# A change to a kernel

A Trainium2 kernel in Tile. Each change is traced through the code before it is run; then its result is given, and at the end why.

## The inputs

From the reference program:

~~~python
D_MODEL = 1024
BATCH = 1
SEQ = 512
DEPTH = 2
GRID_W = 64
CTX_LEN = 256
Q_BLOCK = 128
ROPE_THETA = 10000.0
NORM_EPS = 1e-6
NEG_INF = -1e30
MLA_HEADS = 4
MLA_NOPE = 64
MLA_ROPE = 32
MLA_V = 64
MLA_Q_RANK = 256
MLA_KV_RANK = 128
DIFF_HEADS = 4
DIFF_D = 32
NA_HEADS = 4
NA_D = 64
NA_ROWS = 8
NA_COLS = 16
NA_QCOLS = 16
NA_BAND = 2 * NA_COLS
GQA_HEADS = 4
GQA_KV_HEADS = 2
GQA_D = 64
D_FF = 2816
CONV_W = 3
MIX_SPLITS = (
    MLA_Q_RANK, MLA_KV_RANK, MLA_ROPE,
    DIFF_HEADS * 2 * DIFF_D, DIFF_HEADS * 2 * DIFF_D, DIFF_HEADS * 2 * DIFF_D,
    NA_HEADS * NA_D, NA_HEADS * NA_D, NA_HEADS * NA_D,
    GQA_HEADS * GQA_D, GQA_KV_HEADS * GQA_D, GQA_KV_HEADS * GQA_D,
)
IN_COLS = sum(MIX_SPLITS)
MIX_WIDTH = MLA_HEADS * MLA_V + DIFF_HEADS * 2 * DIFF_D + NA_HEADS * NA_D + GQA_HEADS * GQA_D
kernel_name = 'hybrid_parallel_head_dit_block'
~~~

The reference program's inputs, by name, type and shape:

~~~text
x: float32 [1, 512, 1024]
c: float32 [1, 1024]
ctx: float32 [1, 256, 1024]
c_ctx: float32 [1024]
w_mod: float32 [2, 1024, 6144]
b_mod: float32 [2, 6144]
g_mix: float32 [2, 1024]
w_in: float32 [2, 1024, 2464]
w_out: float32 [2, 1024, 1024]
mla_q_a_g: float32 [2, 256]
mla_w_uq: float32 [2, 256, 384]
mla_kv_a_g: float32 [2, 128]
mla_w_ukv: float32 [2, 128, 512]
mla_q_g: float32 [2, 96]
mla_k_g: float32 [2, 96]
diff_q_g: float32 [2, 32]
diff_k_g: float32 [2, 32]
diff_lq1: float32 [2, 32]
diff_lk1: float32 [2, 32]
diff_lq2: float32 [2, 32]
diff_lk2: float32 [2, 32]
diff_subln_g: float32 [2, 64]
na_q_g: float32 [2, 64]
na_k_g: float32 [2, 64]
na_rpb: float32 [2, 4, 15, 31]
gqa_q_g: float32 [2, 64]
gqa_k_g: float32 [2, 64]
g_ffn: float32 [2, 1024]
w_up: float32 [2, 1024, 5632]
conv_w: float32 [2, 3, 5632]
conv_b: float32 [2, 5632]
w_down: float32 [2, 2816, 1024]
~~~

## The kernel

This version passes the check below.

~~~python
import math
from contextlib import ExitStack
import numpy as np
import concourse.bass as bass
import concourse.tile as tile
from concourse import mybir
from concourse.masks import make_identity
F32 = mybir.dt.float32
F32R = mybir.dt.float32r
AF = mybir.ActivationFunctionType
ALU = mybir.AluOpType
AX = mybir.AxisListType.X
PSUM = bass.MemoryType.PSUM
DRAM = bass.MemoryType.DRAM
P = 128
DM = 1024
NF = 8
TL = 512
TC = 256
T = 768
DEPTH = 2
DFF = 2816
NFF = 22
EPS = 1e-6
GRID = 64
O_CQ, O_CKV, O_KR = 0, 256, 384
O_DQ, O_DK, O_DV = 416, 672, 928
O_NQ, O_NK, O_NV = 1184, 1440, 1696
O_GQ, O_GK, O_GV = 1952, 2208, 2336
G_QA, G_KVA, G_MQ, G_MK = 0, 256, 384, 480
G_DQ, G_DK, G_NQ, G_NK, G_GQ, G_GK = 576, 608, 640, 704, 768, 832
G_LQ1, G_LK1, G_LQ2, G_LK2 = 896, 928, 960, 992
G_TOT = 1024
SC_MLA = 96 ** -0.5
SC_DIFF = 32 ** -0.5
SC_64 = 64 ** -0.5
BAND = (0, 8, 24, 32)
BCLS = (0, 1, 1, 2)
class Gen:
    def __init__(self, it, total):
        self.it, self.total, self.done, self.alive = it, float(total), 0.0, True
    def step(self):
        try:
            self.done += next(self.it) or 0.0
        except StopIteration:
            self.alive = False
    @property
    def frac(self):
        return self.done / self.total
def drain(it):
    for _ in it:
        pass
def weave(*streams):
    gs = [Gen(it, tot) for it, tot in streams]
    while True:
        live = [g for g in gs if g.alive]
        if not live:
            return
        min(live, key=lambda g: g.frac).step()
class Kern:
    def __init__(self, ctx, tc, ins, out):
        self.tc, self.nc, self.i, self.out = tc, tc.nc, ins, out
        self.n = 0
        pool = lambda **k: ctx.enter_context(tc.tile_pool(**k))
        self.cp = pool(name="cp", bufs=1)
        self.big = pool(name="big", bufs=1)
        self.ps = pool(name="ps", bufs=2, space=PSUM)
        self.dr = pool(name="dr", bufs=1, space=DRAM)
        self.dbg = {}
    BUFS = dict(a3=30, w4=13, p3=4, tm=8, tq=30, st=16, pw=3)
    def t(self, tag, shape, dt=F32):
        self.n += 1
        return self.big.tile(shape, dt, tag=tag, name=f"{tag}_{self.n}", bufs=self.BUFS[tag])
    def a3(self, dt=F32):
        return self.t("a3", [P, T], dt)
    def w4(self, dt=F32):
        return self.t("w4", [P, 1024], dt)
    def p3(self, dt=F32):
        return self.t("p3", [P, T], dt)
    def tm(self, dt=F32):
        return self.t("tm", [P, 256], dt)
    def tq(self):
        return self.t("tq", [P, P], F32)
    def st(self, n=16):
        return self.t("st", [P, 16], F32)[:, :n]
    def psum(self, tag, n=512):
        self.n += 1
        bufs = {"s": 2, "pt": 2, "o": 1, "acc": 1}[tag]
        return self.ps.tile([P, 1024 if tag == "s" else 512], F32, tag=tag, name=f"{tag}_{self.n}", bufs=bufs)
    def const(self, name, shape, dt=F32):
        return self.cp.tile(shape, dt, tag=name, name=name)
    def load(self, dst, src):
        self.nc.sync.dma_start(dst, src)
    def split(self, src, hi, lo, hi_eng="act", lo_eng="dve"):
        nc = self.nc
        if hi_eng == "act":
            nc.scalar.activation(hi, src, AF.Copy)
        elif hi_eng == "pool":
            nc.gpsimd.tensor_scalar(hi, src, 1.0, 0.0, op0=ALU.mult, op1=ALU.add)
        else:
            nc.vector.tensor_copy(hi, src)
        e = nc.vector if lo_eng == "dve" else nc.gpsimd
        e.tensor_tensor(lo, src, hi.bitcast(F32), op=ALU.subtract)
    def mm(self, out, lhsT, rhs, start, stop):
        self.nc.tensor.matmul(out, lhsT=lhsT, rhs=rhs, start=start, stop=stop)
    def mm3(self, out, lh, ll, rh, rl, start, stop):
        self.mm(out, lh, rh, start, False)
        self.mm(out, lh, rl, False, False)
        self.mm(out, ll, rh, False, stop)
    def tr(self, out, in_):
        k = in_.shape[0]
        self.nc.tensor.transpose(out, in_, self.ident[:k, :k])
    def rstd(self, ms_sum, inv_n, n):
        nc = self.nc
        m = self.st(n)
        nc.gpsimd.tensor_scalar(m, ms_sum, inv_n, EPS, op0=ALU.mult, op1=ALU.add)
        r = self.st(n)
        nc.gpsimd.tensor_tensor(r, m, self.mhalf[:, :n], op=ALU.pow)
        return r
    def setup(self):
        nc, i = self.nc, self.i
        self.ident = self.const("ident", [P, P])
        make_identity(nc, self.ident)
        self.ones = self.const("ones", [P, 1])
        nc.vector.memset(self.ones, 1.0)
        self.mhalf = self.const("mhalf", [P, 16])
        nc.vector.memset(self.mhalf, -0.5)
        self.pv = self.const("pv", [P, 256])
        self.cv = self.const("cv", [P, 4, 2, 44])
        rows = self.tm()
        self.load(rows, i["prow"])
        pt = self.psum("pt")
        for j in range(2):
            self.tr(pt[:, j * P:(j + 1) * P], rows[:, j * P:(j + 1) * P])
        nc.vector.tensor_copy(self.pv, pt[:, :256])
        cr = self.t("p3", [P, 3, P])
        self.load(cr, i["crow"])
        pt = self.psum("pt")
        for j in range(3):
            self.tr(pt[:, j * P:(j + 1) * P], cr[:, j, :])
        nc.vector.tensor_copy(self.cv.rearrange("p a b c -> p (a b c)"), pt[:, :352])
        self.sc = self.const("sc", [P, 8, 32])
        nc.vector.memset(self.sc, 0.0)
        nc.scalar.activation(self.sc[:, :, 0:2], self.pv[:, 130:146].rearrange("p (s k) -> p k s", s=2), AF.Silu)
        self.mT = [self.const(f"mT{l}", [P, 48, 2]) for l in range(DEPTH)]
        self.aA = [self.const(f"aA{l}", [P, 2, 8, 2]) for l in range(DEPTH)]
        self.xd = self.dr.tile([8, P, T], F32, name="xd")
        self.md = self.dr.tile([8, P, T], F32, name="md")
        self.tabs()
    def tabs(self):
        c = self.const
        self.gqa = c("g_kva", [P, 384])
        self.t_mqn = c("t_mqn", [P, 96])
        self.t_mkt = c("t_mkt", [P, 32])
        self.t_naq = c("t_naq", [P, 64])
        self.t_ctx = c("t_ctx", [P, 2, 96])
        self.t_rp = c("t_rp", [P, 2, 2, 4, 128])
        self.nlam = c("nlam", [P, 1])
    def load_x(self):
        nc = self.nc
        src = []
        for t in (4, 5, 0, 1, 2, 3):
            w = self.w4()
            self.load(w, self.i["x"][t * P:(t + 1) * P, :] if t < 4 else self.i["ctx"][(t - 4) * P:(t - 3) * P, :])
            src.append((t, w))
        src = dict(src)
        self.x = [self.a3() for _ in range(NF)]
        for c0, ts in ((TL, (4, 5)), (0, (0, 1)), (256, (2, 3))):
            for f in range(0, NF, 2):
                pt = self.psum("pt")
                for b in range(2):
                    for k, t in enumerate(ts):
                        self.tr(pt[:, b * 256 + k * P:b * 256 + (k + 1) * P], src[t][:, (f + b) * P:(f + b + 1) * P])
                nc.vector.tensor_copy(self.x[f][:, c0:c0 + 256], pt[:, 0:256])
                nc.scalar.activation(self.x[f + 1][:, c0:c0 + 256], pt[:, 256:512], AF.Copy)
    def mod(self, l, sc):
        nc = self.nc
        acc = self.psum("acc")
        w = self.i["w_mod"][l]
        for k in range(8):
            pcs = []
            for h in range(2):
                t = self.w4()
                self.load(t, w[k * P:(k + 1) * P, sc * 2048 + h * 1024:sc * 2048 + (h + 1) * 1024])
                pcs.append(t)
            for j in range(4):
                nc.tensor.matmul(acc[32 * j:32 * j + 32, :], lhsT=self.sc[:, k, :],
                                 rhs=pcs[j // 2][:, (j % 2) * 512:(j % 2 + 1) * 512],
                                 start=(k == 0), stop=(k == 7), tile_position=(0, 32 * j))
        sb = self.p3()
        nc.scalar.activation(sb[:, :512], acc, AF.Copy)
        pt = self.psum("pt")
        for m in range(4):
            self.tr(pt[:, m * P:(m + 1) * P], sb[:, m * P:(m + 1) * P])
        v = pt.rearrange("p (m j i) -> p j m i", m=4, j=4)[:, :, :, 0:2]
        for j in range(4):
            o = sc * 16 + j * 4
            nc.vector.tensor_tensor(self.mT[l][:, o:o + 4, :], v[:, j], self.pv[:, l * 48 + o:l * 48 + o + 4].unsqueeze(2).to_broadcast([P, 4, 2]), op=ALU.add)
        for which, (need, part, go) in enumerate(((0, 1, 96), (2, 4, 112))):
            if sc == need:
                s = self.mT[l][:, part * 8:part * 8 + 8, :]
                g = self.pv[:, go + l * 8:go + l * 8 + 8].unsqueeze(2).to_broadcast([P, 8, 2])
                nc.vector.scalar_tensor_tensor(self.aA[l][:, which], in0=s, scalar=1.0, in1=g, op0=ALU.add, op1=ALU.mult)
        yield 7000
    def norm(self, l, which, groups, hh, hl):
        nc = self.nc
        sh = self.mT[l][:, which * 24:which * 24 + 8, :]
        a = self.aA[l][:, which]
        for c0, s in groups:
            sl = slice(c0, c0 + 256)
            acc = self.tm()
            nc.scalar.activation(acc, self.x[0][:, sl], AF.Square)
            for f in range(1, NF):
                q = self.tm()
                nc.scalar.activation(q, self.x[f][:, sl], AF.Square)
                nc.vector.tensor_tensor(acc, acc, q, op=ALU.add)
            pt = self.psum("pt")
            for k in range(2):
                nc.tensor.matmul(pt[:, k:k + 1], lhsT=acc[:, k * P:(k + 1) * P], rhs=self.ones, start=True, stop=True)
            ss = self.st(2)
            nc.vector.tensor_copy(ss, pt[:, 0:2])
            r = self.rstd(ss, 1.0 / DM, 2)
            pr = self.psum("pt")
            for k in range(2):
                self.tr(pr[:, k * P:(k + 1) * P], r[:, k:k + 1].to_broadcast([P, P]))
            for f in range(NF):
                u = self.tm()
                nc.vector.tensor_tensor(u, self.x[f][:, sl], pr[:, :256], op=ALU.mult)
                h = self.tm()
                nc.scalar.activation(h, u, AF.Identity, scale=a[:, f, s:s + 1], bias=sh[:, f, s:s + 1])
                self.split(h, hh[f][:, sl], hl[f][:, sl], hi_eng="pool")
    def make_tabs(self, l):
        nc = self.nc
        rope = self.w4()
        self.load(rope[:, :768], self.i["rope"])
        rope = rope[:, :768].rearrange("p (a t d) -> p a t d", a=2, t=4)
        g = self.w4()
        self.load(g, self.i["gains"][l].unsqueeze(0).to_broadcast([P, G_TOT]))
        e = nc.gpsimd
        e.tensor_copy(self.gqa, g[:, 0:384])
        mq, mk = g[:, G_MQ:G_MQ + 96], g[:, G_MK:G_MK + 96]
        self.stt_pool(self.t_mqn[:, :64], mq[:, :64], mk[:, :64], SC_MLA)
        e.tensor_scalar(self.t_mqn[:, 64:96], mq[:, 64:96], SC_MLA, 0.0, op0=ALU.mult, op1=ALU.add)
        e.tensor_copy(self.t_mkt, mk[:, 64:96])
        self.stt_pool(self.t_naq, g[:, G_NQ:G_NQ + 64], g[:, G_NK:G_NK + 64], SC_64)
        e.tensor_scalar(self.t_ctx[:, 0, 0:32], g[:, G_DQ:G_DQ + 32], SC_DIFF, 0.0, op0=ALU.mult, op1=ALU.add)
        e.tensor_scalar(self.t_ctx[:, 0, 32:96], g[:, G_GQ:G_GQ + 64], SC_64, 0.0, op0=ALU.mult, op1=ALU.add)
        e.tensor_copy(self.t_ctx[:, 1, 0:32], g[:, G_DK:G_DK + 32])
        e.tensor_copy(self.t_ctx[:, 1, 32:96], g[:, G_GK:G_GK + 64])
        bc = lambda ap, n: ap.unsqueeze(1).to_broadcast([P, 4, n])
        for qk in range(2):
            for cs in range(2):
                o = self.t_rp[:, qk, cs]
                tail = self.t_mqn[:, 64:96] if qk == 0 else self.t_mkt
                e.tensor_tensor(o[:, :, 0:32], rope[:, cs, :, 0:32], bc(tail, 32), op=ALU.mult)
                e.tensor_tensor(o[:, :, 32:64], rope[:, cs, :, 0:32], bc(self.t_ctx[:, qk, 0:32], 32), op=ALU.mult)
                e.tensor_tensor(o[:, :, 64:128], rope[:, cs, :, 32:96], bc(self.t_ctx[:, qk, 32:96], 64), op=ALU.mult)
        pr = self.st(2)
        tmp = self.tm()
        lq = g[:, G_LQ1:G_LQ1 + 128].rearrange("p (a b c) -> p a b c", a=2, b=2)
        nc.vector.tensor_tensor(tmp[:, :64].rearrange("p (a c) -> p a c", a=2), lq[:, :, 0], lq[:, :, 1], op=ALU.mult)
        nc.vector.tensor_reduce(out=pr, in_=tmp[:, :64].rearrange("p (a c) -> p a c", a=2), axis=AX, op=ALU.add)
        ex = self.st(2)
        nc.scalar.activation(ex, pr, AF.Exp)
        lam_init = 0.8 - 0.6 * math.exp(-0.3 * l)
        nc.vector.tensor_tensor(self.nlam, ex[:, 1:2], ex[:, 0:1], op=ALU.subtract)
        nc.vector.tensor_scalar_add(self.nlam, self.nlam, -lam_init)
    def stt_pool(self, out, a, b, scale):
        e = self.nc.gpsimd
        e.tensor_tensor(out, a, b, op=ALU.mult)
        e.tensor_scalar(out, out, scale, 0.0, op0=ALU.mult, op1=ALU.add)
    def wload(self, src, cols, hi_eng="pool", lo_eng="dve"):
        res = []
        for h in range(2):
            raw, hi, lo = self.w4(), self.w4(F32R), self.w4(F32R)
            v = lambda t: t[:, :4 * cols].rearrange("p (k c) -> p k c", k=4)
            self.load(v(raw), src[h * 512:(h + 1) * 512, :].rearrange("(k p) c -> p k c", p=P))
            self.split(raw[:, :4 * cols], hi[:, :4 * cols], lo[:, :4 * cols], hi_eng, lo_eng)
            res.append((v(hi), v(lo)))
        return res
    def proj_tile(self, w, t, cols, ps):
        sl = slice(t * P, (t + 1) * P)
        for k in range(NF):
            wh, wl = w[k // 4]
            self.mm3(ps, self.hh[k][:, sl], self.hl[k][:, sl], wh[:, k % 4, :cols], wl[:, k % 4, :cols], k == 0, k == NF - 1)
    def rms_heads(self, raw, src, H, d, extra=None):
        nc = self.nc
        sq = self.tm()
        n = H * d
        nc.scalar.activation(sq[:, :n], src, AF.Square)
        ss = self.st(H)
        nc.vector.tensor_reduce(out=ss, in_=sq[:, :n].rearrange("p (h d) -> p h d", h=H), axis=AX, op=ALU.add)
        return ss
    def scale_heads(self, out, in_, r, H, d):
        self.nc.vector.tensor_tensor(out, in_, r.unsqueeze(2).to_broadcast([P, H, d]), op=ALU.mult)
    def rope_pool(self, outs, v, tC, tS, H, d, tmp):
        e = self.nc.gpsimd
        bc = lambda ap: ap.unsqueeze(1).to_broadcast([P, H, d])
        e.tensor_tensor(tmp, v, bc(tS), op=ALU.mult)
        e.tensor_tensor(v, v, bc(tC), op=ALU.mult)
        sw = lambda ap: ap.rearrange("p h (a s e) -> p (h a) s e", a=2, s=2)
        h = H // len(outs)
        for i, o in enumerate(outs):
            g = slice(i * h, (i + 1) * h)
            e.tensor_tensor(sw(o), sw(v[:, g]), sw(tmp[:, g])[:, :, ::-1, :], op=ALU.add)
    def gain_pool(self, v, g, H, d):
        self.nc.gpsimd.tensor_tensor(v, v, g.unsqueeze(1).to_broadcast([P, H, d]), op=ALU.mult)
    def qk_chunk(self, w, H, d, kind, qk, tiles, outs):
        nc = self.nc
        n = H * d
        for t in tiles:
            ps = self.psum("acc")
            self.proj_tile(w, t, n, ps[:, :n])
            outs[t] = self.qk_finish(ps[:, :n], H, d, kind, qk, t)
            yield 2650
    def qk_finish(self, src, H, d, kind, qk, t):
        nc = self.nc
        n = H * d
        nh = n // P
        hp = H // nh
        raw = self.tm()
        nc.scalar.activation(raw[:, :n], src, AF.Copy)
        ss = self.rms_heads(raw, src, H, d)
        r = self.rstd(ss, 1.0 / d, H)
        v = raw[:, :n].rearrange("p (h d) -> p h d", h=H)
        res = [self.tq() for _ in range(nh)]
        o = [x.rearrange("p (h d) -> p h d", h=hp) for x in res]
        if kind == "na" and qk == 1:
            for i in range(nh):
                self.scale_heads(o[i], v[:, i * hp:(i + 1) * hp], r[:, i * hp:(i + 1) * hp], hp, d)
            return res
        self.scale_heads(v, v, r, H, d)
        if kind == "na" or t >= 4:
            co = {"diff": 0, "gqa": 32}.get(kind)
            g = self.t_naq if kind == "na" else self.t_ctx[:, qk, co:co + d]
            for i in range(nh):
                nc.gpsimd.tensor_tensor(o[i], v[:, i * hp:(i + 1) * hp], g.unsqueeze(1).to_broadcast([P, hp, d]), op=ALU.mult)
            return res
        ro = {"diff": 32, "gqa": 64}[kind]
        tmp = self.tm()
        self.rope_pool(o, v, self.t_rp[:, qk, 0, t, ro:ro + d], self.t_rp[:, qk, 1, t, ro:ro + d], H, d,
                       tmp[:, :n].rearrange("p (h d) -> p h d", h=H))
        return res
    def v_split4(self, dst, src):
        nc = self.nc
        s = src.rearrange("p (a b d) -> p a b d", a=2, b=2)
        hi, lo = dst[:, :, 0::3, :], dst[:, :, 1:3, :]
        for a in range(2):
            nc.scalar.activation(hi[:, a], s[:, a], AF.Copy)
            nc.vector.tensor_tensor(lo[:, a], s[:, a], hi[:, a].bitcast(F32), op=ALU.subtract)
    def v_chunk(self, w, outs):
        for t in range(6):
            ps = self.psum("acc")
            self.proj_tile(w, t, 256, ps[:, :256])
            if t % 2 == 0:
                vt = self.w4(F32R)
            d = vt[:, (t % 2) * 512:(t % 2 + 1) * 512].rearrange("p (a s d) -> p a s d", a=2, s=4)
            self.v_split4(d, ps[:, :256])
            outs[t] = d
            yield 2650
    def transpose_split(self, src, b, rows, hi, lo, perm=False):
        nc = self.nc
        lat = [t for t in src if t < 4]
        cx = [t for t in src if t >= 4]
        for ts in (lat, cx):
            if not ts:
                continue
            pt = self.psum("pt")
            for j, t in enumerate(ts):
                self.tr(pt[:rows, j * P:(j + 1) * P], src[t][b][:, :rows])
            n, o = len(ts) * P, ts[0] * P
            if perm and ts is lat:
                for j in range(4):
                    i_ = pt[:rows, :n].rearrange("p (r c) -> p r c", c=GRID)[:, :, 16 * j:16 * j + 16]
                    oh = hi[:rows, j * P:(j + 1) * P].rearrange("p (r c) -> p r c", c=16)
                    ol = lo[:rows, j * P:(j + 1) * P].rearrange("p (r c) -> p r c", c=16)
                    nc.scalar.activation(oh, i_, AF.Copy)
                    nc.vector.tensor_tensor(ol, i_, oh.bitcast(F32), op=ALU.subtract)
            else:
                nc.scalar.activation(hi[:rows, o:o + n], pt[:rows, :n], AF.Copy)
                nc.vector.tensor_tensor(lo[:rows, o:o + n], pt[:rows, :n], hi[:rows, o:o + n].bitcast(F32), op=ALU.subtract)
            yield 110 * len(ts)
    def move(self, dst, src):
        self.nc.sync.dma_start(dst.bitcast(F32), src.bitcast(F32))
    def softmax_tile(self, emit_s, nk, accs=True):
        nc = self.nc
        s = self.psum("s")
        emit_s(s)
        m = self.st(1)
        nc.vector.tensor_reduce(out=m, in_=s[:, :nk], axis=AX, op=ALU.max, negate=True)
        p = self.p3()
        l = self.st(1)
        nc.scalar.activation(p[:, :nk], s[:, :nk], AF.Exp, bias=m, accum_out=l)
        return p, l
    def finish(self, o, N, hb, mix, c0, rs, sub=None, perm_j=None, l_layer=0):
        nc = self.nc
        lb = 64 - hb
        u = self.tm()
        U = u[hb:hb + 64, :N]
        nc.scalar.activation(U, o[lb:lb + 64, :N], AF.Copy)
        nc.vector.tensor_tensor(U, U, o[hb:hb + 64, :N], op=ALU.add)
        nq = N // P
        if sub is not None:
            sq = self.tm()
            nc.scalar.activation(sq[hb:hb + 64, :N], U, AF.Square)
            pt = self.psum("pt")
            for j in range(nq):
                nc.tensor.matmul(pt[:, j:j + 1], lhsT=sq[hb:hb + 64, j * P:(j + 1) * P], rhs=self.ones[hb:hb + 64, :], start=True, stop=True)
            ra = self.st(nq)
            for j in range(nq):
                nc.vector.tensor_copy(ra[:, j:j + 1], rs[j])
            z = self.st(nq)
            nc.vector.tensor_tensor(z, pt[:, :nq], ra, op=ALU.mult)
            nc.vector.tensor_tensor(z, z, ra, op=ALU.mult)
            r = self.rstd(z, 1.0 / 64, nq)
            r2 = self.st(nq)
            nc.gpsimd.tensor_tensor(r2, r, ra, op=ALU.mult)
            rs = [r2[:, j:j + 1] for j in range(nq)]
        pr = self.psum("pt")
        for j in range(nq):
            self.tr(pr[:, j * P:(j + 1) * P], rs[j].to_broadcast([P, P]))
        if perm_j is None:
            dst, a, b = mix[hb:hb + 64, c0:c0 + N], U, pr[hb:hb + 64, :N]
            if sub is not None:
                nc.vector.scalar_tensor_tensor(dst, in0=a, scalar=sub[hb:hb + 64, :], in1=b, op0=ALU.mult, op1=ALU.mult)
            else:
                nc.vector.tensor_tensor(dst, a, b, op=ALU.mult)
        else:
            for j in range(nq):
                jj = perm_j + j
                dst = mix[hb:hb + 64, 0:TL].rearrange("p (r c) -> p r c", c=GRID)[:, :, 16 * jj:16 * jj + 16]
                v = lambda ap: ap[:, j * P:(j + 1) * P].rearrange("p (r c) -> p r c", c=16)
                nc.vector.tensor_tensor(dst, v(U), v(pr[hb:hb + 64, :N]), op=ALU.mult)
    def pt_block(self, ps_list, cols):
        nc = self.nc
        nq = len(ps_list)
        pt = self.psum("pt")
        for a, c in enumerate(cols):
            for j, p in enumerate(ps_list):
                o = (a * nq + j) * P
                self.tr(pt[:, o:o + P], p[:, c:c + P])
        n = len(cols) * nq * P
        w = self.t("pw", [P, 1024], F32R)
        nc.scalar.activation(w[:, 0:n], pt[:, :n], AF.Copy)
        nc.vector.tensor_tensor(w[:, 512:512 + n], pt[:, :n], w[:, 0:n].bitcast(F32), op=ALU.subtract)
        v = lambda t: t.rearrange("p (a q) -> p a q", a=len(cols))
        return v(w[:, 0:n]), v(w[:, 512:512 + n])
    def s_pass(self, s, passes, q0, segs):
        for i, (qa, ka) in enumerate(passes):
            for col, ks, n in segs:
                self.mm(s[:, col:col + n], qa[:, q0:q0 + P], ks(ka), i == 0, i == len(passes) - 1)
    def diff_combine(self, pa, la, pb, lb, nk):
        nc = self.nc
        c = self.st(1)
        nc.vector.reciprocal(c, lb)
        nc.vector.scalar_tensor_tensor(c, in0=la, scalar=self.nlam[:, 0:1], in1=c, op0=ALU.mult, op1=ALU.mult)
        nc.vector.scalar_tensor_tensor(pa[:, :nk], in0=pb[:, :nk], scalar=c[:, 0:1], in1=pa[:, :nk], op0=ALU.mult, op1=ALU.add)
        r = self.st(1)
        nc.vector.reciprocal(r, la)
        return pa, r
    def probs(self, halves, q0, segs, nk):
        res = []
        for passes in halves:
            res.append(self.softmax_tile(lambda s: self.s_pass(s, passes, q0, segs), nk))
        if len(res) == 2:
            return self.diff_combine(*res[0], *res[1], nk)
        p, l = res[0]
        r = self.st(1)
        self.nc.vector.reciprocal(r, l)
        return p, r
    def attn_lat(self, halves, v, hb, mix, sub=None, l=0):
        segs = [(0, lambda k: k[:, 0:512], 512), (512, lambda k: k[:, 512:768], 256)]
        for qp in range(2):
            ps, rs = [], []
            for qi in range(2):
                p, r = self.probs(halves, (2 * qp + qi) * P, segs, T)
                ps.append(p)
                rs.append(r)
                yield 330 * sum(len(h) for h in halves)
            o = self.psum("o")
            for b in range(3):
                hi, lo = self.pt_block(ps, [2 * b * P, (2 * b + 1) * P])
                for a in range(2):
                    kt = 2 * b + a
                    self.mm(o[:, :256], v(kt), hi[:, a, :], kt == 0, False)
                    self.mm(o[:, :256], v(kt), lo[:, a, :], False, kt == 5)
                yield 4 * 110 + 4 * 110
            self.finish(o, 256, hb, mix, qp * 256, rs, sub=sub, l_layer=l)
            yield 250
    def attn_na(self, passes, kT, vb, v, hb, mix, bias):
        bh, bl = bias
        for qp in range(2):
            ps, rs = [], []
            for qi in range(2):
                j = 2 * qp + qi
                bs = BAND[j]
                def emit(s):
                    n = len(passes)
                    for i, (qa, ka) in enumerate(passes):
                        q = qa[:, j * P:(j + 1) * P]
                        band = ka[:, 0:TL].rearrange("p (r c) -> p r c", c=GRID)[:, :, bs:bs + 32]
                        self.mm(s[:, 0:256], q, band, i == 0, False)
                    cl = BCLS[j]
                    self.mm(s[:, 0:256], self.identr, bh[:, cl * 256:(cl + 1) * 256], False, False)
                    self.mm(s[:, 0:256], self.identr, bl[:, cl * 256:(cl + 1) * 256], False, True)
                    for i, (qa, ka) in enumerate(passes):
                        q = qa[:, j * P:(j + 1) * P]
                        self.mm(s[:, 512:768], q, ka[:, TL:T], i == 0, i == n - 1)
                s = self.psum("s")
                emit(s)
                sv = s.rearrange("p (a b) -> p a b", a=2)[:, :, 0:256]
                m = self.st(1)
                nc = self.nc
                nc.vector.tensor_reduce(out=m, in_=sv, axis=mybir.AxisListType.XY, op=ALU.max, negate=True)
                p = self.p3()
                lsum = self.st(1)
                nc.scalar.activation(p[:, :512].rearrange("p (a b) -> p a b", a=2), sv, AF.Exp, bias=m, accum_out=lsum)
                r = self.st(1)
                nc.vector.reciprocal(r, lsum)
                ps.append(p)
                rs.append(r)
                yield 1000
            o = self.psum("o")
            hi, lo = self.pt_block(ps, [256, 384])
            for a in range(2):
                self.mm(o[:, :256], v(4 + a), hi[:, a, :], a == 0, False)
                self.mm(o[:, :256], v(4 + a), lo[:, a, :], False, False)
            yield 880
            hi, lo = self.pt_block(ps, [0, 128])
            for qi in range(2):
                j = 2 * qp + qi
                for a in range(2):
                    q = slice(qi * P, (qi + 1) * P)
                    self.mm(o[:, q], vb(j, a), hi[:, a, q], False, False)
                    self.mm(o[:, q], vb(j, a), lo[:, a, q], False, a == 1 and qi == 1)
            yield 1260
            self.finish(o, 256, hb, mix, 0, rs, perm_j=2 * qp)
            yield 250
    def attn_ctx(self, halves, v, hb, mix, sub=None):
        ps, rs = [], []
        for qi in range(2):
            p, r = self.probs(halves, TL + qi * P, [(0, lambda k: k[:, TL:T], 256)], 256)
            ps.append(p)
            rs.append(r)
            yield 110 * sum(len(h) for h in halves)
        o = self.psum("o")
        hi, lo = self.pt_block(ps, [0, 128])
        for a in range(2):
            self.mm(o[:, :256], v(4 + a), hi[:, a, :], a == 0, False)
            self.mm(o[:, :256], v(4 + a), lo[:, a, :], False, a == 1)
        yield 880
        self.finish(o, 256, hb, mix, TL, rs, sub=sub)
        yield 250
    def spill_mix(self, u, mix, with_ctx):
        n = T if with_ctx else TL
        self.load(self.md[u, :, :n], mix[:, :n])
    def win(self, l, c0, n):
        return self.wload(self.i["w_in"][l][:, c0:c0 + n], n)
    def proj_gqa(self, l, st):
        wq, wk = self.win(l, O_GQ, 256), None
        nc = self.nc
        st["q"], st["k"], st["v"] = {}, {}, {}
        yield from self.qk_chunk(wq, 4, 64, "gqa", 0, self.qtiles(l), st["q"])
        wk = self.win(l, O_GK, 256)
        for t in range(6):
            ps = self.psum("acc")
            self.proj_tile(wk, t, 256, ps[:, :256])
            if t % 2 == 0:
                vt = self.w4(F32R)
            d = vt[:, (t % 2) * 512:(t % 2) * 512 + 384].rearrange("p (g s d) -> p g s d", g=2, s=3)
            sv = ps[:, P:2 * P].rearrange("p (g d) -> p g d", g=2)
            nc.scalar.activation(d[:, :, 0], sv, AF.Copy)
            nc.scalar.activation(d[:, :, 2], sv, AF.Copy)
            nc.vector.tensor_tensor(d[:, :, 1], sv, d[:, :, 0].bitcast(F32), op=ALU.subtract)
            st["v"][t] = d
            st["k"][t] = self.qk_finish(ps[:, :P], 2, 64, "gqa", 1, t)
            yield 2650
        A, B = self.a3(F32R), self.a3(F32R)
        yield from self.transpose_split(st["k"], 0, P, A, B)
        st["kd"], st["kl"] = [], []
        for g in range(2):
            kd, kl = self.a3(F32R), self.a3(F32R)
            for h in range(2):
                self.move(kd[64 * h:64 * h + 64], A[64 * g:64 * g + 64])
                self.move(kl[64 * h:64 * h + 64], B[64 * g:64 * g + 64])
            st["kd"].append(kd)
            st["kl"].append(kl)
        yield from self.q_stack(l, st, 0)
    def qtiles(self, l):
        return list(range(6)) if l == 0 else list(range(4))
    def nq(self, l):
        return T if l == 0 else TL
    def q_stack(self, l, st, u, perm=False):
        A, B = self.a3(F32R), self.a3(F32R)
        yield from self.transpose_split(st["q"], u, P, A, B, perm=perm)
        n = self.nq(l)
        q0, q1 = self.a3(F32R), self.a3(F32R)
        self.move(q0[0:64, :n], A[0:64, :n])
        self.move(q0[64:128, :n], B[0:64, :n])
        self.move(q1[0:64, :n], B[64:128, :n])
        self.move(q1[64:128, :n], A[64:128, :n])
        st["qs", u] = (q0, q1)
    def attn_gqa(self, l, st, u):
        mix = self.a3()
        for h in range(2):
            q, kd, kl = st["qs", u][h], st["kd"][u], st["kl"][u]
            hb = 64 * h
            halves = [[(q, kd), (q[hb:hb + 64], kl[hb:hb + 64])]]
            v = lambda kt: st["v"][kt][:, u, h:h + 2, :].rearrange("p s d -> p (s d)")
            yield from self.attn_lat(halves, v, hb, mix)
            if l == 0:
                yield from self.attn_ctx(halves, v, hb, mix)
        self.spill_mix(6 + u, mix, l == 0)
    def proj_diff(self, l, st):
        w = self.win(l, O_DQ, 256)
        st["q"], st["k"], st["v"] = {}, {}, {}
        yield from self.qk_chunk(w, 8, 32, "diff", 0, self.qtiles(l), st["q"])
        w = self.win(l, O_DK, 256)
        yield from self.qk_chunk(w, 8, 32, "diff", 1, range(6), st["k"])
        w = self.win(l, O_DV, 256)
        yield from self.v_chunk(w, st["v"])
        yield from self.diff_stack(l, st, 0)
    def diff_stack(self, l, st, u):
        qa, qb = self.a3(F32R), self.a3(F32R)
        yield from self.transpose_split(st["q"], u, P, qa, qb)
        ka, kb = self.a3(F32R), self.a3(F32R)
        yield from self.transpose_split(st["k"], u, P, ka, kb)
        n = self.nq(l)
        st["s", u] = []
        for h in range(4):
            q, k = self.a3(F32R), self.a3(F32R)
            r = slice(32 * h, 32 * h + 32)
            for i, (a, b) in enumerate(((qa, ka), (qa, kb), (qb, ka))):
                self.move(q[32 * i:32 * i + 32, :n], a[r, :n])
                self.move(k[32 * i:32 * i + 32], b[r])
            st["s", u].append((q, k))
        yield 0
    def attn_diff(self, l, st, u):
        mix = self.a3()
        sub = self.pv[:, 146 + l:147 + l]
        for h in range(2):
            halves = []
            for s in range(2):
                q, k = st["s", u][2 * h + s]
                halves.append([(q[:96], k[:96])])
            v = lambda kt: st["v"][kt][:, u, 2 * h:2 * h + 2, :].rearrange("p s d -> p (s d)")
            yield from self.attn_lat(halves, v, 64 * h, mix, sub=self.gsub)
            if l == 0:
                yield from self.attn_ctx(halves, v, 64 * h, mix, sub=self.gsub)
        self.spill_mix(2 + u, mix, l == 0)
    def proj_na(self, l, st):
        w = self.win(l, O_NQ, 256)
        st["q"], st["k"], st["v"] = {}, {}, {}
        yield from self.qk_chunk(w, 4, 64, "na", 0, self.qtiles(l), st["q"])
        w = self.win(l, O_NK, 256)
        yield from self.qk_chunk(w, 4, 64, "na", 1, range(6), st["k"])
        w = self.win(l, O_NV, 256)
        yield from self.v_chunk(w, st["v"])
        st["vb"] = {}
        for j in range(4):
            vt = self.w4(F32R)
            for a in range(2):
                d = vt[:, a * 512:(a + 1) * 512]
                for r in range(4):
                    row = 4 * a + r
                    s = st["v"][row // 2].rearrange("p a s d -> p (a s d)")
                    p0 = (row % 2) * 64 + BAND[j]
                    self.move(d[32 * r:32 * r + 32, :], s[p0:p0 + 32, :])
                st["vb"][j, a] = d.rearrange("p (a s d) -> p a s d", a=2, s=4)
        yield from self.na_stack(l, st, 0)
    def na_stack(self, l, st, u):
        yield from self.q_stack(l, st, u, perm=True)
        A, B = self.a3(F32R), self.a3(F32R)
        yield from self.transpose_split(st["k"], u, P, A, B)
        kd = []
        for h in range(2):
            k = self.a3(F32R)
            for i in range(2):
                self.move(k[64 * i:64 * i + 64], A[64 * h:64 * h + 64])
            kd.append(k)
        st["ks", u] = (kd, B)
    def na_bias(self, l, h):
        nc = self.nc
        raw = self.a3()
        v = raw.rearrange("p (c k) -> p c k", c=3)
        for r in range(8):
            self.load(v[16 * r:16 * r + 16], self.i["rpbx"][l, h, :, :, 7 - r:15 - r, :].rearrange("c q a b -> q c (a b)"))
        mask = self.a3()
        self.load(mask, self.i["namask"])
        nc.gpsimd.tensor_tensor(raw, raw, mask, op=ALU.add)
        hi, lo = self.a3(F32R), self.a3(F32R)
        self.split(raw, hi, lo, hi_eng="pool")
        return hi, lo
    def attn_na_unit(self, l, st, u):
        mix = self.a3()
        for h in range(2):
            bias = self.na_bias(l, 2 * u + h)
            q = st["qs", u][h]
            kd, kl = st["ks", u][0][h], st["ks", u][1]
            hb = 64 * h
            passes = [(q, kd), (q[hb:hb + 64], kl[hb:hb + 64])]
            pick = lambda t: t[:, u, 2 * h:2 * h + 2, :].rearrange("p s d -> p (s d)")
            v = lambda kt: pick(st["v"][kt])
            vb = lambda j, a: pick(st["vb"][j, a])
            yield from self.attn_na(passes, None, vb, v, hb, mix, bias)
            if l == 0:
                yield from self.attn_ctx([passes], v, hb, mix)
        self.spill_mix(4 + u, mix, l == 0)
    def proj_mla(self, l, st):
        nc = self.nc
        w = self.win(l, O_CQ, 256)
        cq = {}
        for t in self.qtiles(l):
            ps = self.psum("acc")
            self.proj_tile(w, t, 256, ps[:, :256])
            cq[t] = self.low_rank(ps, 256, 0)
            yield 2650
        st["cq"] = []
        for b in range(2):
            A, B = self.a3(F32R), self.a3(F32R)
            yield from self.transpose_split(cq, b, P, A, B)
            st["cq"].append((A, B))
        w = self.win(l, O_CKV, 160)
        ckv, st["kr"], st["krs"] = {}, {}, {}
        for t in range(6):
            ps = self.psum("acc")
            self.proj_tile(w, t, 160, ps[:, :160])
            ckv[t] = self.low_rank(ps, 128, 256)
            keep = self.t("kr", [P, 33])
            kr = self.st2()
            nc.scalar.activation(kr[:, 0:32], ps[:, 128:160], AF.Copy)
            nc.scalar.activation(kr[:, 32:64], ps[:, 128:160], AF.Square, accum_out=keep[:, 32:33])
            if t >= 4:
                nc.gpsimd.tensor_tensor(keep[:, 0:32], kr[:, 0:32], self.t_mkt, op=ALU.mult)
            else:
                self.rope_pool([keep[:, 0:32].unsqueeze(1)], kr[:, 0:32].unsqueeze(1), self.t_rp[:, 1, 0, t, 0:32],
                               self.t_rp[:, 1, 1, t, 0:32], 1, 32, kr[:, 64:96].unsqueeze(1))
            st["kr"][t] = keep
            yield 2650
        A, B = self.a3(F32R), self.a3(F32R)
        yield from self.transpose_split(ckv, 0, P, A, B)
        st["ckv"] = (A, B)
        yield from self.mla_unit(l, st, 0)
    def st2(self):
        return self.tq()
    def low_rank(self, ps, n, go):
        nc = self.nc
        sq, ss = self.tm(), self.st(1)
        nc.scalar.activation(sq[:, :n], ps[:, :n], AF.Square, accum_out=ss)
        r = self.rstd(ss, 1.0 / n, 1)
        res = [self.tq() for _ in range(n // P)]
        for b, o in enumerate(res):
            c = b * P
            nc.vector.scalar_tensor_tensor(o, in0=ps[:, c:c + P], scalar=r[:, 0:1], in1=self.gqa[:, go + c:go + c + P], op0=ALU.mult, op1=ALU.mult)
        return res
    def mla_unit(self, l, st, u):
        nc = self.nc
        wq = []
        for k in range(2):
            pass
        raw, hi, lo = self.w4(), self.w4(F32R), self.w4(F32R)
        v3 = lambda t: t[:, :384].rearrange("p (k c) -> p k c", k=2)
        self.load(v3(raw), self.i["w_uq"][l][:, u * 192:(u + 1) * 192].rearrange("(k p) c -> p k c", p=P))
        self.load(raw[:, 384:640], self.i["w_ukv"][l][:, u * 256:(u + 1) * 256])
        self.split(raw[:, :640], hi[:, :640], lo[:, :640], "pool")
        qh, ql = v3(hi), v3(lo)
        kh, kl = hi[:, 384:640], lo[:, 384:640]
        qn = {}
        for t in self.qtiles(l):
            sl = slice(t * P, (t + 1) * P)
            ps = self.psum("acc")
            for k in range(2):
                ch, cl = st["cq"][k]
                self.mm3(ps[:, :192], ch[:, sl], cl[:, sl], qh[:, k, :], ql[:, k, :], k == 0, k == 1)
            raw = self.tm()
            nc.scalar.activation(raw[:, :192], ps[:, :192], AF.Copy)
            ss = self.rms_heads(raw, ps[:, :192], 2, 96)
            r = self.rstd(ss, 1.0 / 96, 2)
            v = raw[:, :192].rearrange("p (h d) -> p h d", h=2)
            self.scale_heads(v, v, r, 2, 96)
            res = [self.tq() for _ in range(2)]
            tmp = self.tm()[:, :128].rearrange("p (a h d) -> p a h d", a=2, h=2)
            if t < 4:
                tail = v[:, :, 64:96]
                for cs in range(2):
                    nc.gpsimd.tensor_tensor(tmp[:, cs], tail, self.t_rp[:, 0, cs, t, 0:32].unsqueeze(1).to_broadcast([P, 2, 32]), op=ALU.mult)
            for h in range(2):
                if t >= 4:
                    nc.gpsimd.tensor_tensor(res[h][:, 0:96], v[:, h], self.t_mqn, op=ALU.mult)
                else:
                    nc.gpsimd.tensor_tensor(res[h][:, 0:64], v[:, h, 0:64], self.t_mqn[:, 0:64], op=ALU.mult)
                    sw = lambda ap: ap.rearrange("p (a s e) -> p a s e", a=2, s=2)
                    nc.gpsimd.tensor_tensor(sw(res[h][:, 64:96]), sw(tmp[:, 0, h]), sw(tmp[:, 1, h])[:, :, ::-1, :], op=ALU.add)
            qn[t] = res
            yield 630
        st["mq", u] = []
        for h in range(2):
            A, B = self.a3(F32R), self.a3(F32R)
            yield from self.transpose_split(qn, h, 96, A, B)
            st["mq", u].append((A, B))
        kn, st["v", u] = {}, {}
        ch, cl = st["ckv"]
        for t in range(6):
            sl = slice(t * P, (t + 1) * P)
            ps = self.psum("acc")
            self.mm3(ps[:, :256], ch[:, sl], cl[:, sl], kh, kl, True, True)
            pv = ps[:, :256].rearrange("p (h s d) -> p h s d", h=2, s=2)
            sq = self.tm()
            nc.scalar.activation(sq[:, :P].rearrange("p (h d) -> p h d", h=2), pv[:, :, 0], AF.Square)
            ss = self.st(2)
            nc.vector.tensor_reduce(out=ss, in_=sq[:, :P].rearrange("p (h d) -> p h d", h=2), axis=AX, op=ALU.add)
            keep = st["kr"][t]
            nc.vector.tensor_scalar_add(ss, ss, keep[:, 32:33])
            r = self.rstd(ss, 1.0 / 96, 2)
            kn[t] = [self.tq() for _ in range(2)]
            for h in range(2):
                nc.scalar.activation(kn[t][h][:, 0:64], pv[:, h, 0], AF.Copy, scale=r[:, h:h + 1])
                nc.gpsimd.tensor_tensor(kn[t][h][:, 64:96], keep[:, 0:32], r[:, h:h + 1].to_broadcast([P, 32]), op=ALU.mult)
            if t % 2 == 0:
                vt = self.w4(F32R)
            d = vt[:, (t % 2) * 512:(t % 2) * 512 + 256].rearrange("p (s d) -> p s d", s=4)
            nc.scalar.activation(d[:, 0::3], pv[:, :, 1], AF.Copy)
            nc.vector.tensor_tensor(d[:, 1:3], pv[:, :, 1], d[:, 0::3].bitcast(F32), op=ALU.subtract)
            st["v", u][t] = d
            yield 330
        st["mk", u] = []
        for h in range(2):
            A, B = self.a3(F32R), self.a3(F32R)
            yield from self.transpose_split(kn, h, 96, A, B)
            st["mk", u].append((A, B))
    def attn_mla(self, l, st, u):
        mix = self.a3()
        for h in range(2):
            qh, ql = st["mq", u][h]
            kh, kl = st["mk", u][h]
            halves = [[(qh[:96], kh[:96]), (qh[:96], kl[:96]), (ql[:96], kh[:96])]]
            v = lambda kt: st["v", u][kt][:, 2 * h:2 * h + 2, :].rearrange("p s d -> p (s d)")
            yield from self.attn_lat(halves, v, 64 * h, mix)
            if l == 0:
                yield from self.attn_ctx(halves, v, 64 * h, mix)
        self.spill_mix(u, mix, l == 0)
    def accumulate(self, l, part, wts, acts, cols):
        nc = self.nc
        tags = ("o", "acc", "pt", "pt")
        for c0, n, s in cols:
            for f in range(NF):
                ps = self.psum(tags[f % 4])
                K = len(wts)
                for k in range(K):
                    wh, wl = wts[k]
                    ah, al = acts[k]
                    fs = slice(f * P, (f + 1) * P)
                    self.mm3(ps[:, :n], wh[:, fs], wl[:, fs], ah[:, c0:c0 + n], al[:, c0:c0 + n], k == 0, k == K - 1)
                g = self.mT[l][:, part * 8 + f, s:s + 1]
                nc.vector.scalar_tensor_tensor(self.x[f][:, c0:c0 + n], in0=ps[:, :n], scalar=g, in1=self.x[f][:, c0:c0 + n], op0=ALU.mult, op1=ALU.add)
                yield K * 3 * 0.425 * max(n, 256)
    def krow(self, src, k, hi_eng="pool", lo_eng="dve"):
        raw, hi, lo = self.w4(), self.w4(F32R), self.w4(F32R)
        self.load(raw, src[k * P:(k + 1) * P, :])
        self.split(raw, hi, lo, hi_eng, lo_eng)
        return hi, lo
    def load_mix(self, u, with_ctx):
        n = T if with_ctx else TL
        raw, hi, lo = self.a3(), self.a3(F32R), self.a3(F32R)
        self.load(raw[:, :n], self.md[u, :, :n])
        self.split(raw[:, :n], hi[:, :n], lo[:, :n], "pool")
        return hi, lo
    def out_part(self, l, us, cols):
        for u0 in range(0, len(us), 2):
            pair = us[u0:u0 + 2]
            acts = [self.load_mix(u, l == 0) for u in pair]
            wts = [self.krow(self.i["w_out"][l], u) for u in pair]
            yield from self.accumulate(l, 2, wts, acts, cols)
    def up_w(self, l, tile_):
        raw, hi, lo = self.w4(), self.w4(F32R), self.w4(F32R)
        v = lambda t: t.rearrange("p (k c) -> p k c", k=8)
        self.load(v(raw), self.i["w_up"][l][:, tile_ * P:(tile_ + 1) * P].rearrange("(k p) c -> p k c", p=P))
        self.split(raw, hi, lo, "act", "dve")
        return v(hi), v(lo)
    def up_tile(self, l, w, ti, segs):
        nc = self.nc
        wh, wl = w
        s = self.psum("s")
        for c0, n in segs:
            for k in range(NF):
                self.mm3(s[:, c0:c0 + n], wh[:, k], wl[:, k], self.hh[k][:, c0:c0 + n], self.hl[k][:, c0:c0 + n], k == 0, k == NF - 1)
        N = sum(n for _, n in segs)
        cv = lambda a: self.cv[:, a, l, ti:ti + 1]
        y = self.p3()
        nc.scalar.activation(y[:, :N], s[:, :N], AF.Identity, scale=cv(1), bias=cv(3))
        for c0, n in segs:
            nc.vector.scalar_tensor_tensor(y[:, c0 + 1:c0 + n], in0=s[:, c0:c0 + n - 1], scalar=cv(0), in1=y[:, c0 + 1:c0 + n], op0=ALU.mult, op1=ALU.add)
            nc.vector.scalar_tensor_tensor(y[:, c0:c0 + n - 1], in0=s[:, c0 + 1:c0 + n], scalar=cv(2), in1=y[:, c0:c0 + n - 1], op0=ALU.mult, op1=ALU.add)
        return y, N
    def ffn(self, l):
        nc = self.nc
        segs = [(TL, TC), (0, TL)] if l == 0 else [(0, TL)]
        CH = 3
        cols_in = [(TL, TC, 1), (0, TL, 0)] if l == 0 else [(0, TL, 0)]
        cols_last = [(TL, TC, 1), (0, 256, 0), (256, 256, 0)] if l == 0 else [(0, 256, 0), (256, 256, 0)]
        chunks = [list(range(i, min(i + CH, NFF))) for i in range(0, NFF, CH)]
        pend = None
        ups = {}
        prep = lambda i: ups.__setitem__(i, (self.up_w(l, i), self.up_w(l, NFF + i)))
        prep(0)
        for ci, ch in enumerate(chunks):
            acts, wts = [], []
            for n_, i in enumerate(ch):
                if i + 1 < NFF:
                    prep(i + 1)
                wa, wg = ups.pop(i)
                ya, N = self.up_tile(l, wa, i, segs)
                yg, _ = self.up_tile(l, wg, NFF + i, segs)
                nc.scalar.activation(yg[:, :N], yg[:, :N], AF.Silu)
                nc.vector.tensor_tensor(yg[:, :N], yg[:, :N], ya[:, :N], op=ALU.mult)
                hi, lo = self.a3(F32R), self.a3(F32R)
                self.split(yg[:, :N], hi[:, :N], lo[:, :N], "pool")
                acts.append((hi, lo))
                if n_ == 0 and pend is not None:
                    drain(self.accumulate(l, 5, *pend, cols_in))
                    pend = None
                wts.append(self.krow(self.i["w_down"][l], i, "act"))
            pend = (wts, acts)
        drain(self.accumulate(l, 5, *pend, cols_last))
    def body(self):
        nc, i = self.nc, self.i
        self.setup()
        self.BUFS["kr"] = 6
        self.identr = self.const("identr", [P, P], F32R)
        nc.vector.tensor_copy(self.identr, self.ident)
        drain(self.mod(0, 0))
        self.load_x()
        self.make_tabs(0)
        for l in range(DEPTH):
            self.layer(l)
        self.store()
    def layer(self, l):
        nc, i = self.nc, self.i
        with_ctx = l == 0
        lam_init = 0.8 - 0.6 * math.exp(-0.3 * l)
        self.gsub = self.const(f"gsub{l}", [P, 1])
        nc.vector.tensor_scalar_mul(self.gsub, self.pv[:, 146 + l:147 + l], 1.0 - lam_init)
        if l > 0:
            self.make_tabs(l)
        self.hh = [self.a3(F32R) for _ in range(NF)]
        self.hl = [self.a3(F32R) for _ in range(NF)]
        self.norm(l, 0, [(TL, 1), (0, 0), (256, 0)], self.hh, self.hl)
        for f in range(NF):
            n = T if with_ctx else TL
            self.load(self.xd[f, :, :n], self.x[f][:, :n])
        G, D, N, M = {}, {}, {}, {}
        drain(self.proj_gqa(l, G))
        def chain(*g):
            for x in g:
                yield from x
        weave((chain(self.attn_gqa(l, G, 0), self.q_stack(l, G, 1), self.attn_gqa(l, G, 1)), 40000),
              (self.proj_diff(l, D), 48000))
        if l == 0:
            mods = chain(self.mod(0, 1), self.mod(0, 2))
        else:
            mods = iter(())
        weave((chain(self.attn_diff(l, D, 0), self.diff_stack(l, D, 1), self.attn_diff(l, D, 1)), 45000),
              (self.proj_na(l, N), 48000), (mods, 14000))
        weave((chain(self.attn_na_unit(l, N, 0), self.na_stack(l, N, 1), self.attn_na_unit(l, N, 1)), 32000),
              (self.proj_mla(l, M), 40000))
        self.x = [self.a3() for _ in range(NF)]
        n = T if with_ctx else TL
        for f in range(NF):
            self.load(self.x[f][:, :n], self.xd[f, :, :n])
        cols = [(TL, TC, 1), (0, TL, 0)] if with_ctx else [(0, TL, 0)]
        weave((chain(self.attn_mla(l, M, 0), self.mla_unit(l, M, 1), self.attn_mla(l, M, 1)), 45000),
              (self.out_part(l, [2, 3, 4, 5, 6, 7], cols), 48000))
        cols = [(TL, TC, 1), (0, 256, 0), (256, 256, 0)] if with_ctx else [(0, 256, 0), (256, 256, 0)]
        drain(self.out_part(l, [0, 1], cols))
        self.hh = [self.a3(F32R) for _ in range(NF)]
        self.hl = [self.a3(F32R) for _ in range(NF)]
        grp = [(TL, 1), (0, 0), (256, 0)] if with_ctx else [(0, 0), (256, 0)]
        self.norm(l, 1, grp, self.hh, self.hl)
        if l + 1 < DEPTH:
            for sc in range(3):
                drain(self.mod(l + 1, sc))
        self.ffn(l)
    def store(self):
        nc = self.nc
        for t in range(4):
            for h in range(2):
                pt = self.psum("pt")
                for b in range(4):
                    self.tr(pt[:, b * P:(b + 1) * P], self.x[h * 4 + b][:, t * P:(t + 1) * P])
                o = self.p3()
                if h == 0:
                    nc.vector.tensor_copy(o[:, :512], pt)
                else:
                    nc.scalar.activation(o[:, :512], pt, AF.Copy)
                self.load(self.out[t * P:(t + 1) * P, h * 512:(h + 1) * 512], o[:, :512])
def _tables():
    def ang(rot):
        nf = rot // 4
        inv = np.power(np.float32(10000.0), -np.arange(nf, dtype=np.float32) / np.float32(nf)).astype(np.float32)
        t = np.arange(TL)
        ar = (t // GRID).astype(np.float32)[:, None] * inv
        ac = (t % GRID).astype(np.float32)[:, None] * inv
        return np.concatenate([ar, ar, ac, ac], axis=-1)
    res = np.zeros((P, 2, 4, 96), np.float32)
    for d, o in ((32, 0), (64, 32)):
        a = ang(d)
        sgn = np.repeat(np.array([1, -1, 1, -1], np.float32), d // 4)
        res[:, 0, :, o:o + d] = np.cos(a).reshape(4, P, d).transpose(1, 0, 2)
        res[:, 1, :, o:o + d] = (np.sin(a) * sgn).reshape(4, P, d).transpose(1, 0, 2)
    return res
def _mask():
    m = np.zeros((P, 3, 8, 32), np.float32)
    for cl, j in ((0, 0), (1, 1), (2, 3)):
        for c in range(16):
            q = 16 * j + c
            ws = min(max(q - 8, 0), GRID - 16)
            k = BAND[j] + np.arange(32)
            bad = (k < ws) | (k >= ws + 16)
            for r in range(8):
                m[r * 16 + c, cl][:, bad] = -1e30
    return m.reshape(P, 768)
def _layout(inp):
    a = {k: np.ascontiguousarray(v) for k, v in inp.items()}
    L = DEPTH
    prow = np.zeros((256, P), np.float32)
    prow[0:96] = a["b_mod"].reshape(96, P)
    prow[96:112] = a["g_mix"].reshape(16, P)
    prow[112:128] = a["g_ffn"].reshape(16, P)
    prow[130:138] = a["c"].reshape(8, P)
    prow[138:146] = a["c_ctx"].reshape(8, P)
    prow[146:148] = np.concatenate([a["diff_subln_g"]] * 2, axis=1)
    crow = np.zeros((384, P), np.float32)
    crow[:352] = np.concatenate([a["conv_w"].transpose(1, 0, 2), a["conv_b"][None]], axis=0).reshape(352, P)
    gains = np.concatenate([a[n] for n in ("mla_q_a_g", "mla_kv_a_g", "mla_q_g", "mla_k_g", "diff_q_g", "diff_k_g",
                                           "na_q_g", "na_k_g", "gqa_q_g", "gqa_k_g", "diff_lq1", "diff_lk1",
                                           "diff_lq2", "diff_lk2")], axis=1)
    idx = np.zeros((3, 16, 32), np.int64)
    for cl, dlt in enumerate((0, -8, -16)):
        idx[cl] = np.clip(dlt + np.arange(32)[None, :] - np.arange(16)[:, None] + 15, 0, 30)
    rpbx = np.ascontiguousarray(a["na_rpb"][:, :, :, idx].transpose(0, 1, 3, 4, 2, 5))
    return {
        "x": a["x"][0], "ctx": a["ctx"][0],
        "prow": np.ascontiguousarray(prow.reshape(2, P, P).transpose(1, 0, 2).reshape(P, 256)),
        "crow": np.ascontiguousarray(crow.reshape(3, P, P).transpose(1, 0, 2)),
        "gains": np.ascontiguousarray(gains), "rpbx": rpbx,
        "rope": _tables().reshape(P, 768), "namask": _mask(),
        "w_mod": a["w_mod"], "w_in": a["w_in"], "w_out": a["w_out"], "w_uq": a["mla_w_uq"], "w_ukv": a["mla_w_ukv"],
        "w_up": a["w_up"], "w_down": a["w_down"],
    }
def kernel(**inputs):
    import concourse.bacc as _bacc
    from concourse.bass_utils import run_bass_kernel_spmd as _run
    nc = _bacc.Bacc("TRN2", target_bir_lowering=False, num_devices=1)
    arrays, aps = {}, {}
    for name, v in _layout(inputs).items():
        arrays[f"in_{name}"] = np.ascontiguousarray(v)
        aps[name] = nc.dram_tensor(f"in_{name}", v.shape, F32, kind="ExternalInput").ap()
    out = nc.dram_tensor("out_0", (TL, DM), F32, kind="ExternalOutput").ap()
    with tile.TileContext(nc) as tc:
        with ExitStack() as ctx:
            Kern(ctx, tc, aps, out).body()
    r = _run(nc, [arrays], core_ids=[0])
    return r.results[0]["out_0"].reshape(1, TL, DM)
~~~

## The check

Each version is built for the chip and then run in the instruction-level simulator with its race detector on. The run must end, and the outputs must be finite and agree with the reference within bounds. A version can fail by a data race, a semaphore race, a deadlock, NaN or inf, wrong values, a read of memory that it has not written, or a refusal by the build. The simulator fills memory that was never written with NaN and refuses most reads of bytes that still belong to an earlier tile. Tile gives a tile its slot at its first write; tiles of one tag take their slots in the order in which the code first writes them, while other ready work may be reordered; a deadlock over slots is found when the kernel is built. The race detector takes semaphore waits and drains, with what follows from them, as order. Queue order serves between TensorE's matmuls and transposes, except in the row-tile case below; on another engine it does not order a compute instruction's write after an earlier compute instruction's read, whatever the distance. It also counts as data races, when nothing orders them, two engines on one PSUM bank and 32-partition quadrant, reads included; two matmuls from different row tiles of one tiling mode into one bank and quadrant; and two Pool instructions in which different Q7 cores both read or both write the same 16 partitions, the cores being counted from each operand's start partition. A wait on an engine's compute instruction covers its earlier compute instructions. Most reads of SBUF or PSUM bytes last written under another tensor's name are refused, padding included.

## Change 1, to the kernel above

~~~diff
--- before.py
+++ after.py
@@ -67,7 +67,7 @@
         self.ps = pool(name="ps", bufs=2, space=PSUM)
         self.dr = pool(name="dr", bufs=1, space=DRAM)
         self.dbg = {}
-    BUFS = dict(a3=30, w4=13, p3=4, tm=8, tq=30, st=16, pw=3)
+    BUFS = dict(a3=28, w4=11, p3=6, tm=10, tq=30, st=16, pw=3)
     def t(self, tag, shape, dt=F32):
         self.n += 1
         return self.big.tile(shape, dt, tag=tag, name=f"{tag}_{self.n}", bufs=self.BUFS[tag])
~~~

### Trace

1. The single hunk changes `BUFS`: `a3` 30→28, `w4` 13→11, `p3` 4→6, `tm` 8→10. It touches only slot counts of SBUF tags; `tq`, `st`, `pw`, `kr`, the PSUM tags, shapes and indices stay.

2. Space. `a3` and `p3` are 768·4 = 3072 B, `w4` is 4096 B, `tm` is 1024 B per partition. The change is −2·3072 − 2·4096 + 2·3072 + 2·1024 = −6144 B. The total shrinks, so no space refusal arises here.

3. `p3` and `tm` only grow. More slots in these tags cannot add a slot wait. Ordering on reuse is generated per tile, so no race comes from this. Closed.

4. `a3` in `norm`: `self.x` holds 8, and `self.hh` and `self.hl` hold 8 each, so 24 of 28. Fits.

5. `a3` in `diff_stack`: hh/hl 16, `qa, qb, ka, kb` 4, and four `(q, k)` pairs 8, which makes 28. Is a gqa tile still needed there? In layer 0 the diff stream stands at 47700/48000 = 0.994 after 18 projections, and resumes once gqa is past it, at 40370/40000. Gqa's last `finish` and spill are written before the stacked pairs, since diff passes 1.0167 at 48800. Exactly 28; it fits. For u=1 the u=0 pairs are dead, and NA has not yet stacked at 0.444. Also 28.

6. `a3` in the NA/MLA weave, layer 0. The cq stacks (4) are written near 0.40, and hh/hl live until ckv t=5, near 0.83. Unit 1 head 0 starts at 22020/32000 = 0.688 with `q0, q1, kd0, kd1, B` = 5. `mask` dies at the add before `hi` is written, so `raw, hi, lo` = 3. The sum is 16+4+5+3 = 28. The suspicion of 29 closes on `nc.gpsimd.tensor_tensor(raw, raw, mask, op=ALU.add)` preceding `split`.

7. `w4` at the same weave. After `proj_na`, `st["v"]` holds 3 tiles (`if t % 2 == 0: vt = self.w4(F32R)` over six t) and `vb` holds 4, one per j. All 7 are read until attention unit 1. `proj_mla` begins with `wload`: half 0 leaves hi and lo; half 1 needs raw, hi, lo. That is 7+2+3 = 12. Thirteen slots cover it, eleven do not.

8. Can NA finish first and release v/vb? Half 1's `lo` feeds `self.mm3` for k ≥ 4 of cq tile 0. Its `low_rank` writes `ss` of tag `st`. The weave places this after NA's first softmax step only; NA's later `m` and `lsum` are `st` tiles written after `ss` in code order. Thus they wait for `ss`, `ss` waits for the matmuls, these wait for `lo`, `lo` waits for a slot held by v/vb, and v/vb wait for NA's later softmaxes. This is a cycle.

9. `a3` in `ffn`, as a second place. x 8 plus hh/hl 16 = 24 remain held: x is updated by every `accumulate`, and hh/hl are read by every `up_tile` through i=21. `CH = 3` gives chunk 0 three `(hi, lo)` pairs. First trip i=0: 26. i=1: 28. i=2: `hi` would be tile 29 and `lo` tile 30.

10. Can anything free a slot in step 9? The first `accumulate` loops `for k in range(K)` with K=3 inside each f, so even f=0 reads the i=2 pair. It cannot retire the i=0 pair without it. Could the up projections of later tiles run ahead and free hh/hl? Their `y` tiles need `p3`: ya and yg of i=2 are held until the blocked split, and six slots reach only i=4. Tiles up to i=21 cannot complete. With 30 slots the three pairs fit exactly (24+6); the next chunk's `hi` then only waits for an `accumulate` that does not depend on it. With 28 the cycle is closed on every schedule, in both layers.

11. Other `a3` place: the last weave holds M 14, x 8 and `load_mix` 5, which is 27 before `mix` is written, then 14+8+4+1 = 27. It fits.

12. Ranking. The `w4` cycle of steps 7–8 comes earliest in code, and the `a3` cycle of steps 9–10 is certain by plain count: 30 tiles needed at once, 28 slots. Both are slot deadlocks, which are found when the kernel is built, before any value or race could appear. The forecast is a deadlock.

Verdict before the run: it deadlocks (chance of passing: 2 in 100).

### Result

The version deadlocked.

~~~text
DeadlockException: Deadlock detected!
Tile a3_2387_9166 (needed by I-9168, InstTensorScalarPtr from kernel.py::99) is waiting for a slot of tag 'a3' of pool 'big' (bufs=28); all of that tag's slots are held by a3_1721_6485, a3_1722_6486, a3_1723_6487, a3_1724_6488, a3_1725_6489, a3_1726_6490, a3_1727_6491, a3_1728_6492, a3_2181_8267, a3_2182_8268, a3_2183_8269, a3_2184_8270, a3_2185_8271, a3_2186_8272, a3_2187_8273, a3_2188_8274, a3_2189_8275, a3_2190_8276, a3_2191_8277, a3_2192_8278, a3_2193_8279, a3_2194_8280, a3_2195_8281, a3_2196_8282, a3_2357_8898, a3_2358_8899, a3_2372_9032, a3_2373_9033.
Tile o_2408_9348 (needed by I-9349, InstMatmult from kernel.py::105) is waiting for a slot of tag 'o' of pool 'ps' (bufs=1); all of that tag's slots are held by o_2404_9304.
Tile acc_2409_9359 (needed by I-9360, InstMatmult from kernel.py::105) is waiting for a slot of tag 'acc' of pool 'ps' (bufs=1); all of that tag's slots are held by acc_2405_9315.
Tile pt_2410_9370 (needed by I-9371, InstMatmult from kernel.py::105) is waiting for a slot of tag 'pt' of pool 'ps' (bufs=2); all of that tag's slots are held by pt_2406_9326, pt_2407_9337.
Tile w4_2439_9621 (needed by I-9624, InstActivation from kernel.py::97) is waiting for a slot of tag 'w4' of pool 'big' (bufs=11); all of that tag's slots are held by w4_2360_8903, w4_2361_8904, w4_2375_9037, w4_2376_9038, w4_2390_9171, w4_2391_9172, w4_2421_9481, w4_2422_9482, w4_2436_9615, w4_2437_9616, w4_2438_9620.
If the tiles on a line above must be live at the same time, raise bufs= for their tag or give some of them another tag.
  line 1059, in kernel: with tile.TileContext(nc) as tc:
~~~

## Trying a fix

Steps 9 and 10 found it: `a3_2387` is `hi` of i=2 and the 28 listed holders are 24 plus two pairs. The o, acc, pt and w4 waits follow from it. A repair supplies two `a3` slots, which also spares layer 1 the same cycle.

~~~diff
--- before.py
+++ after.py
@@ -68,5 +68,5 @@
         self.dr = pool(name="dr", bufs=1, space=DRAM)
         self.dbg = {}
-    BUFS = dict(a3=28, w4=11, p3=6, tm=10, tq=30, st=16, pw=3)
+    BUFS = dict(a3=30, w4=11, p3=6, tm=10, tq=30, st=16, pw=3)
     def t(self, tag, shape, dt=F32):
         self.n += 1
~~~

Thirty slots hold 24+6, so the accumulate can run. Space returns to exactly the passing total: -8192+6144+2048 = 0. The risk is `w4=11`. NA attention reads only `v(4)`, `v(5)` and `vb`, so five tiles plus five for `wload` make ten, not step 7's twelve. In `ffn`, six `w_down` tiles, four up tiles and one raw reach 11, and `up_tile` frees four. Layer 1 repeats these counts, so passing is likely. Chance of passing: 93 in 100.

The patched version passed the check.

The run confirms that thirty `a3` slots and `w4=11` suffice in both layers; it was not run on a chip. The patch cures the fault for the check. It gives up the cut of `a3` and, with it, the 6144 B that the change had freed. That layer 1 would have met the same cycle rests on the count alone: no run reached layer 1 with 28 slots. No other place needs mending.

## Why change 1 failed

A tile keeps its slot until its last access, and the next tile of the tag waits while every slot of the tag is held. In `ffn` the widest moment is 24 persistent tiles plus `CH` pairs. Before the change the count of slots matched that need exactly, with none to spare, so any cut of this tag closed the cycle.

On a chip. The build stops while the instructions are being ordered, so no program exists and nothing reaches a chip.

The trace in hindsight. Steps 9 and 10 decided it, and they name the tile the message names.

Step 7, "All 7 are read until attention unit 1", is false: the v tiles of t 0 to 3 end with the moves into `vb`. So "eleven do not" is false too. Step 8's "This is a cycle" and step 12's "`w4` cycle" fall with it; the patched version keeps `w4=11`.

Step 10, "ya and yg of i=2 are held until the blocked split", is false. `ya` ends at the multiply. By `p3` alone, six slots let i=6 finish, not "only i=4", which is still short of 21.

Step 10's claim for layer 1 is not run. The failing build reached layer 0's `ffn` with 28 slots, so that layer's earlier peaks fit; the pass settles them for layer 1 with 30 slots only.

To carry over. When a tag's `bufs` is lowered, count the tiles live together at the widest moment of the whole kernel, here in `ffn` 24 persistent plus 2 per activation times `CH`. For each tile counted as held, find the last line that really reads or writes it, index by index.
